# A change to a kernel

A Trainium2 kernel in raw Bass. Each change is traced through the code before it is run; then its result is given, and at the end why.

## The inputs

From the reference program:

~~~python
D_MODEL = 1024
BATCH = 1
SEQ = 512
DEPTH = 1
HEAD_DIM = 64
ATTN_SCALE = HEAD_DIM ** -0.5
QBLK = 128
A_HEADS = 8
A_LATENT = 128
IDX_HEADS = 8
IDX_DIM = 64
IDX_SCALE = (IDX_HEADS * IDX_DIM) ** -0.5
TOPK_MAX = 256
B_HEADS = 4
C_GROUPS = ((128, 1), (512, 4), (2048, 16))
C_HEADS_PER_GROUP = 4
C_HEADS = C_HEADS_PER_GROUP * len(C_GROUPS)
N_BUCKETS = 32
MAX_DISTANCE = 2048
N_BIAS_HEADS = A_HEADS + B_HEADS + C_HEADS
D_FF = -(-8 * D_MODEL // (3 * 256)) * 256
N_BRANCH = 3
IN_SPLITS = (A_HEADS * HEAD_DIM, A_LATENT, IDX_HEADS * IDX_DIM, IDX_DIM, IDX_HEADS,
             B_HEADS * 2 * HEAD_DIM, B_HEADS * 2 * HEAD_DIM, B_HEADS * 2 * HEAD_DIM,
             C_HEADS * HEAD_DIM, C_HEADS * HEAD_DIM, C_HEADS * HEAD_DIM,
             D_MODEL, D_MODEL, D_MODEL)
IN_WIDTH = sum(IN_SPLITS)
EPS = 1e-6
kernel_name = 'hybrid_dsa_diff_dilated_gated_block'
_drawn_inputs = setup_inputs
def setup_inputs(seed: int = 0) -> dict:
    key = jax.random.key(seed)
    ks = jax.random.split(key, 24)
    f32 = jnp.float32
    nrm = lambda k, shape, s: jax.random.normal(k, shape, f32) * s
    gain = lambda k, shape: 1.0 + 0.02 * jax.random.normal(k, shape, f32)
    L, D = DEPTH, D_MODEL
    return {
        'x': nrm(ks[0], (BATCH, SEQ, D), 1.0),
        'c': nrm(ks[1], (BATCH, D), 1.0),
        'w_ada': nrm(ks[2], (L, D, 6 * D), D ** -0.5),
        'b_ada': nrm(ks[3], (L, 6 * D), 0.02),
        'g_norm1': gain(ks[4], (L, D)),
        'w_in': nrm(ks[5], (L, D, IN_WIDTH), D ** -0.5),
        'w_uk': nrm(ks[6], (L, A_HEADS, HEAD_DIM, A_LATENT), HEAD_DIM ** -0.5),
        'w_uv': nrm(ks[7], (L, A_HEADS, A_LATENT, HEAD_DIM), A_LATENT ** -0.5),
        'g_kv': gain(ks[8], (L, A_LATENT)),
        'lam_q1': nrm(ks[9], (L, HEAD_DIM), 0.1),
        'lam_k1': nrm(ks[10], (L, HEAD_DIM), 0.1),
        'lam_q2': nrm(ks[11], (L, HEAD_DIM), 0.1),
        'lam_k2': nrm(ks[12], (L, HEAD_DIM), 0.1),
        'g_subln': gain(ks[13], (L, 2 * HEAD_DIM)),
        'w_branch_a': nrm(ks[14], (L, A_HEADS * HEAD_DIM, D), (A_HEADS * HEAD_DIM) ** -0.5),
        'w_branch_b': nrm(ks[15], (L, B_HEADS * 2 * HEAD_DIM, D), (B_HEADS * 2 * HEAD_DIM) ** -0.5),
        'w_branch_c': nrm(ks[16], (L, C_HEADS_PER_GROUP * HEAD_DIM, D), (C_HEADS_PER_GROUP * HEAD_DIM) ** -0.5),
        'w_out': nrm(ks[17], (L, D, D), D ** -0.5),
        'g_norm2': gain(ks[18], (L, D)),
        'w_gate_up': nrm(ks[19], (L, D, 2 * D_FF), D ** -0.5),
        'w_down': nrm(ks[20], (L, D_FF, D), D_FF ** -0.5),
        'rel_bias': nrm(ks[21], (N_BUCKETS, N_BIAS_HEADS), 0.5),
        'g_final': gain(ks[22], (D,)),
    }
def setup_inputs(seed=0):
    import zlib
    import numpy as np
    out = dict(_drawn_inputs(seed))
    spreads = {}
    factors = {'g_norm1': 4.097,
     'g_kv': 8.0,
     'lam_q1': 22.987,
     'lam_k1': 34.566,
     'lam_k2': 40.128,
     'g_subln': 28.778,
     'g_norm2': 4.641,
     'g_final': 8.138,
     'lam_q2': 8.0}
    for name, (base, spread) in spreads.items():
        noise = np.random.default_rng([zlib.crc32(name.encode()), seed]).standard_normal(out[name].shape)
        drawn = base * np.exp(spread * noise) if base else spread * noise
        out[name] = __import__('jax').numpy.asarray(drawn.astype(out[name].dtype))
    for name, factor in factors.items():
        out[name] = (out[name] * factor).astype(out[name].dtype)
    return out
~~~

## The kernel

This version passes the check below. Parts that the changes do not touch are left out, as marked.

~~~python
from contextlib import ExitStack
import concourse.bass as bass
from concourse import mybir
F32 = mybir.dt.float32
F32R = mybir.dt.float32r
ALU = mybir.AluOpType
ACT = mybir.ActivationFunctionType
P = 128
D = 1024
S = 512
KT = D // P
NBLK = S // P
DH = 64
A_H, B_H, C_H = 8, 4, 4
DFF = 2816
FT = DFF // P
CW = 256
TOPK = 128
EPS = 1e-6
ATTN_SCALE = DH ** -0.5
IDX_SCALE = (8 * 64) ** -0.5
LAM_INIT = 0.8 - 0.6
BIG = 1e30
UNSEEN = -3.0e38
TAKEN = -3.4e38
COL_AQ, COL_AKV, COL_IQ, COL_IKW = 0, 512, 640, 1152
COL_BQ, COL_BK, COL_BV = 1224, 1736, 2248
COL_CQ, COL_CK, COL_CV = 2760, 3528, 4296
COL_Z = 5064
W_AB, W_C0, W_C1 = 640, 384, 256
FL_AB = 0
# ... lines 32 to 34 left out
FL_W = FL_C2 + 4 * W_C1
ROW_AB, ROW_C0, ROW_C1, ROW_C2, ROW_W = 0, 640, 1024, 1280, 1536
CH_A, CH_CQK, CH_CV, CH_BQK, CH_BV, CH_Z, CH_OUT, CH_GU, CH_DN, CH_END = 0, 6, 12, 14, 18, 20, 40, 44, 66, 78
TL_A, TL_CQK, TL_CV, TL_ATT = 0, 14, 26, 30
MIX_C1, MIX_A, MIX_B, N_MIX = 16, 32, 64, 80
N_STEP = 88
STEP_OC = 49
Z_STEPS = (66, 69, 72, 76, 80, 84)
NL_RING, NLB_RING = 4, 7
def transposed_upto(v):
    return min(v - 3 if v < MIX_B else v - 2, N_MIX - 1)
def multiplied_upto(v):
    return min((v - 3 if v < MIX_B else v - 2) - 1, N_MIX - 1)
def transposes_at(v):
    return range(max(transposed_upto(v - 1) + 1, 0), transposed_upto(v) + 1)
def products_at(v):
    return range(max(multiplied_upto(v - 1) + 1, 0), multiplied_upto(v) + 1)
def subs_of(v):
    return [v] if v < MIX_B else [MIX_B + 2 * (v - MIX_B), MIX_B + 2 * (v - MIX_B) + 1]
def mix_of(k):
    return k if k < MIX_B else MIX_B + (k - MIX_B) // 2
def blk_of(v):
    return v // 4 if v < MIX_A else v % 4
def width_of(v):
    if v < MIX_C1:
        return P if v < 4 else 2 * P
    if v < MIX_A:
        return 2 * P
    return P * (v % 4 + 1)
def index_steps(t):
    return range(4 * (t - 7), 4 * (t - 7) + 4) if t < 10 else range(12 + 3 * (t - 10), 15 + 3 * (t - 10))
def qlat_at(v):
    return (v - 30) // 4 if 30 <= v < 62 and (v - 30) % 4 == 0 else None
def uv_after(p):
    return (p - 36) // 4 if 36 <= p <= 64 and p % 4 == 0 else None
def ob_at(v):
    return (v - 73) // 4 if 73 <= v <= 85 and (v - 73) % 4 == 0 else None
def dense_at(v):
    if v < MIX_A:
        return ("bqk", v // 4), range(2 * (v % 4), 2 * (v % 4) + 2)
    n, part = divmod(v - MIX_A - 2, 4)
    if 0 <= n < 8 and part < 3:
        return ("bv", n), (range(0, 3), range(3, 6), range(6, 8))[part]
    for n, v0 in enumerate(Z_STEPS):
        if v0 <= v < v0 + 3:
            return ("z", n), (range(0, 3), range(3, 6), range(6, 8))[v - v0]
    return None
def dense_ending_at(v):
    d = dense_at(v)
    return d[0] if d is not None and KT - 1 in d[1] else None
def chunk_starting_at(v):
    return {0: 14, 8: 15, 16: 16, 24: 17, MIX_A + 2: 18, MIX_A + 18: 19, Z_STEPS[0]: 20, Z_STEPS[2]: 21,
            Z_STEPS[4]: 22}.get(v)
def attention_tiles():
    names = []
    for v in range(N_STEP):
        if qlat_at(v) is not None:
            names.append(("qlat", qlat_at(v)))
        if dense_at(v) is not None and 0 in dense_at(v)[1]:
            names.append(dense_at(v)[0])
        for p in products_at(v):
            if uv_after(p) is not None:
                names.append(("uv", uv_after(p)))
        if v == STEP_OC:
            names += [("oc", 0), ("oc", 1)]
        if ob_at(v) is not None:
            names.append(("ob", ob_at(v)))
    return {n: TL_ATT + t for t, n in enumerate(names)}
ATT_TILE = attention_tiles()
TL_Z = TL_ATT + len(ATT_TILE)
TL_OUT = TL_Z + 42
def tile_z(g):
    return TL_Z + 6 + 12 * (g - 1) if g else TL_Z
def chunk_z(g):
    return CH_Z + 5 * g
TL_GU = TL_OUT + 8
TL_DN = TL_GU + 44
assert TL_Z % 2 == 0
def use(n, i=0, per=0):
    assert per % 2 == 0
    return n % 2, n // 2 + (per // 2) * i
def hybrid_block(nc, a, out):
    ctx = ExitStack()
    def place(name, at_kb, shape, dt=F32):
        return nc.alloc_sbuf_tensor_at(name, shape, dt, offset=16512 + int(at_kb * 1024))
    def sem(name):
        return ctx.enter_context(nc.semaphore(name))
    with ctx:
# ... lines 123 to 131 left out
        R = 84.5
# ... lines 133 to 143 left out
        ada1_sum = [place(f"ada1_sum{g}", R + 103 + 4 * g, [P, D]) for g in range(2)]
        aq_T = place("aq_T", R + 0, [P, 4, S])
        kv_T = place("kv_T", R + 8, [P, S])
        kv_nat = place("kv_nat", R + 10, [P, NBLK, P])
        score = place("score", R + 12, [P, 1152])
# ... lines 149 to 156 left out
        cv = place("cv", R + 57, [P, NBLK, 3 * CW])
        bqk = place("bqk", R + 69, [P, 8, S])
        bv = place("bv", R + 85, [P, NBLK, 2 * CW])
        nl = [place(f"nl{b}", R + 17 + 2 * b, [P, S]) for b in range(NL_RING)]
        w_uk = place("w_uk_sb", R + 25, [P, 4, P])
# ... lines 162 to 165 left out
        oa_lo = place("oa_lo", R + 41, [P, 4, S], F32R)
        ob_hi = place("ob_hi", R + 49, [P, 4, S], F32R)
        ob_lo = place("ob_lo", R + 57, [P, 4, S], F32R)
        oc_hi = place("oc_hi", R + 93, [P, 2, S], F32R)
        oc_lo = place("oc_lo", R + 97, [P, 2, S], F32R)
        o_near = place("o_near", R + 101, [P, NBLK, CW])
        o_far = place("o_far", R + 105, [P, NBLK, CW + 8])
        tab = [place(f"tab{b}", R + 109.25 + 2 * b, [P, S]) for b in range(2)]
        tab_near = place("tab_near", R + 109.25, [P, C_H, 2 * P])
        tab_far = place("tab_far", R + 113.25, [P, C_H, 2 * P])
        tm = [place(f"tm{b}", R + 113.25 + 2 * b, [P, S]) for b in range(2)]
        qlat = [place(f"qlat{b}", R + 117.25 + 2 * b, [P, S]) for b in range(2)]
        nlb = [place(f"nlb{b}", R + 113.25 + 2 * b, [P, S]) for b in range(3)]
        w_uv = place("w_uv_sb", R + 121.25, [P, A_H, DH])
        mg_lo = place("mg_lo", R + 0, [P, KT, S], F32R)
        z0 = place("z0", R + 0, [P, 6, S])
        ada3 = place("ada3", 0, [P, KT, D])
        ada3_sum = place("ada3_sum", R + 21, [P, D])
        sig_a = place("sig_a", R + 17, [P, 2, S])
        sig_b = place("sig_b", R + 21, [P, 2, S])
        mg = place("mg", R + 25, [P, 2, S])
        gate_t = place("gate_t", R + 29, [P, 2, S])
        ada2_sum = place("ada2_sum", R + 101, [P, D])
        ada2 = [place(f"ada2_{b}", R + 105 + 8 * b, [P, 2, D]) for b in range(2)]
        mg_hi = place("mg_hi", R + 69, [P, KT, S], F32R)
# ... lines 191 to 207 left out
        def col(n):
            taken[0] += n
            assert taken[0] <= 768
            return cst[:, taken[0] - n:taken[0]]
# ... lines 212 to 224 left out
        def bank(name):
            return ctx.enter_context(nc.psum_tensor(name, [P, S], F32))
# ... lines 227 to 231 left out
        row_dram = nc.dram_tensor("row_flat", [1, FL_W], F32, kind="Internal").ap()
        rep_dram = nc.dram_tensor("row_copies", [P, FL_W], F32, kind="Internal").ap()
        far_dram = nc.dram_tensor("far_rows", [S, CW + 8], F32, kind="Internal").ap()
# ... lines 235 to 341 left out
        def wait_tile_made(eng, t, i=0, per=0):
            b, k = use(t, i, per)
            eng.wait_ge(tile_made[b], k + 1)
        def out_bank(b, half_):
            return [[s_ps[0], s_ps[1], o_ps[0], o_ps[1]], [t_ps[1], tile_ps[0], tile_ps[1], s_ps[0]]][half_][b]
        def xt_bank(kt):
            return [s_ps[0], s_ps[1], t_ps[0], t_ps[1]][kt % 4]
        def wait_tile_out(eng, t):
            b, k = use(t)
            eng.wait_ge(tile_out[b], k + 1)
        def nl_of(k):
            if k < MIX_B:
                return nl[k % NL_RING], (k - NL_RING if k >= NL_RING else None)
            j = k - MIX_B
            b = (nlb + nl)[j % NLB_RING]
            if j < 3:
                return b, None
            return b, (MIX_B - 7 + j if j < 7 else mix_of(k - NLB_RING))
        def table_of(v):
            w = width_of(v)
            if v < MIX_C1:
                return tab_near[:, v % 4, 2 * P - w:2 * P]
            if v < MIX_A:
                return tab_far[:, v % 4, :]
            return tab[(v // 4) % 2][:, S - w:S]
        w_in = a["w_in"][0]
        def cols(c0, n):
            return w_in[:, c0:c0 + n].rearrange("(k p) n -> p k n", p=P)
# ... lines 370 to 372 left out
            def load(n, parts):
                s, k = use(n)
                if k:
                    sp.wait_ge(w_split[s], k)
                for kt, c0, src in parts:
                    sp.dma_start(w_raw[s][:, 0:kt, c0:c0 + src.shape[2]], src).then_inc(w_loaded[s], 16)
                    n_loaded[s] += 1
# ... lines 380 to 410 left out
            def branch_cols(name, g):
                return a[name][0][:, g * CW:(g + 1) * CW].rearrange("(k p) n -> p k n", p=P)
            def toeplitz(f0, pitch, n_rows, w):
                dims = [[FL_W - 1, P]] + ([[pitch, n_rows]] if n_rows > 1 else []) + [[1, w]]
                return bass.AP(tensor=rep_dram.tensor, offset=f0 + P - 1, ap=dims)
# ... lines 416 to 450 left out
            def load_ada2(n, j):
                if j < 2:
                    sp.wait_ge(mod_made, n + 2)
                else:
                    sp.wait_ge(ada2_added, 8 * n + 2 * (j - 1))
                sp.dma_start(ada2[j % 2][:], a["w_ada"][0][2 * j * P:2 * (j + 1) * P, (n + 2) * D:(n + 3) * D]
                             .rearrange("(k p) n -> p k n", p=P)).then_inc(ada2_in[j % 2], 16)
# ... lines 458 to 471 left out
            def load_main(n, src):
                s, k = use(n)
                sp.wait_ge(w_split[s], k)
                sp.dma_start(w_raw[s][:, 0:src.shape[0] // P, :], src.rearrange("(k p) n -> p k n", p=P)) \
                    .then_inc(w_loaded[s], 16)
# ... lines 477 to 519 left out
            def power(n, dst, src, w):
                pool.wait_ge(pow_in, n)
                pool.tensor_tensor(dst, src, half[:, 0:w], ALU.pow).then_inc(pow_out, 1)
# ... lines 523 to 533 left out
            def mask_table(v):
                h, i = divmod(v - MIX_A, 4)
                if i == 0:
                    return
                w = width_of(v)
                off = P * i * (i + 1) // 2 - P
                pool.wait_ge(tab_in[h % 2], 16 * (h // 2 + 1))
                pool.wait_ge(mask_ready, 1)
                pool.wait_ge(shifted, max(v - 1, MIX_A))
                pool.tensor_tensor(tm[v % 2][:, 0:w], table_of(v), score[:, off:off + w], ALU.add) \
                    .then_inc(masked, 1)
# ... lines 545 to 560 left out
            def add_squares(m, total, src, made):
                pool.wait_ge(made, m + 1)
                n = 2 + 2 * (total + m)
                if m:
                    pool.tensor_tensor(sq_t[:], src, src, ALU.mult).then_inc(pool_seq, 1)
                    pool.wait_ge(pool_seq, n + 1)
                    pool.tensor_tensor(sq_acc[:], sq_acc[:], sq_t[:], ALU.add).then_inc(pool_seq, 1)
                else:
                    pool.tensor_tensor(sq_acc[:], src, src, ALU.mult).then_inc(pool_seq, 2)
                pool.wait_ge(pool_seq, n + 2)
# ... lines 571 to 585 left out
        def _(pe):
            def chunk_ready(n, i=0, per=0):
                s, k = use(n, i, per)
                pe.wait_ge(w_split[s], k + 1)
                return s
            def tile_start(t, i=0, per=0):
                b, k = use(t, i, per)
                if t >= 2:
                    pe.wait_ge(tile_out[b], k)
                return b
            def project(s, t, x_hi, x_lo, kts, m0, mw=P, i=0, per=0, first=True, last=True, ready=None):
                b = tile_start(t, i, per) if first else use(t, i, per)[0]
                for n, (kw, kx) in enumerate(kts):
# ... lines 599 to 609 left out
            def project_two(n, t, i=0, per=0, tper=0, mw=(P, P), x=(h_hi, h_lo), kts=straight, ready=None):
                s = chunk_ready(n, i, per)
                for m in range(2):
                    project(s, t + m, *x, kts, m * P, mw[m], i, tper, ready=None if m else ready)
            def mod_columns(sums, n, m0, i=0):
                for m in range(n):
                    mm = pe.matmul(mod_ps[:, bass.ds(m0 + m + 8 * i, 1)], sums[:, m * P:(m + 1) * P], ones[:, 0:1],
                                   start=True, stop=True)
                mm.then_inc(mod_made, 1)
# ... lines 619 to 622 left out
            for j in range(3):
                pe.matmul([t_ps[0], t_ps[1], s_ps[1]][j][0:24, :], relb[:, :], onehot[:, j * S:(j + 1) * S],
                          start=True, stop=True).then_inc(pe0, 1)
            pe.wait_ge(x_scaled, NBLK)
            pe.wait_ge(brow_out, 3)
# ... lines 628 to 639 left out
            def index_scores(n):
                h, i = n // 3, n % 3 + 1
                if n >= 4:
                    pe.wait_ge(idx_relu, n - 3)
                ps = [s_ps[0], s_ps[1], t_ps[0], t_ps[1]][n % 4]
                pe.matmul(ps[:, 0:P * (i + 1)], iq_split[:, h, i * P:(i + 1) * P],
                          ik_hi[:, 0:P * (i + 1)], start=True, stop=False)
                pe.matmul(ps[:, 0:P * (i + 1)], iq_split[:, h, i * P:(i + 1) * P],
                          ik_lo[:, 0:P * (i + 1)], start=False, stop=True).then_inc(idx_made, 1)
            s = chunk_ready(3)
            project(s, 6, h_hi, h_lo, straight, 0)
# ... lines 651 to 683 left out
            def turn_values(m):
                wait_tile_out(pe, TL_CV + m)
                if m >= 2:
                    pe.wait_ge(cv_copied, m - 1)
                for r in range(NBLK):
                    mm = pe.transpose(t_ps[m % 2][:, r * P:(r + 1) * P], pt[m % 2][:, r * P:(r + 1) * P], ident[:])
                mm.then_inc(cv_turned, 1)
# ... lines 691 to 699 left out
            def near(t, h):
                return cqk[DH * (h % 2):DH * (h % 2) + DH, t + h // 2, :]
            def scores(k):
                v = mix_of(k)
                w, i = width_of(v), blk_of(v)
                if k >= 2:
                    pe.wait_ge(shifted, k - 1)
                ps = s_ps[k % 2]
                if v < MIX_C1:
                    h = v % 4
                    mm = pe.matmul(ps[:, 0:w], near(0, h)[:, i * P:(i + 1) * P],
                                   near(6, h)[:, (i + 1) * P - w:(i + 1) * P], start=True, stop=True)
                elif v < MIX_A:
                    h, r = v % 4, (v - MIX_C1) // 4
                    for g in range(2):
                        mm = pe.matmul(ps[:, g * P:(g + 1) * P], near(2 + 2 * g, h)[:, r * P:(r + 1) * P],
                                       near(8 + 2 * g, h)[:, r * P:(r + 1) * P], start=True, stop=True)
                elif v < MIX_B:
                    h = (v - MIX_A) // 4
                    if i == 0:
                        wait_tile_out(pe, ATT_TILE["qlat", h])
                    mm = pe.matmul(ps[:, 0:w], qlat[h % 2][:, i * P:(i + 1) * P], kv_T[:, 0:w], start=True, stop=True)
                else:
                    h, m = (v - MIX_B) // 4, k % 2
                    mm = pe.matmul(ps[:, 0:w], bqk[DH * m:DH * m + DH, h, i * P:(i + 1) * P],
                                   bqk[DH * m:DH * m + DH, 4 + h, 0:w], start=True, stop=True)
                mm.then_inc(scores_made, 1)
            def transpose_probs(v):
                if v < MIX_A:
                    pe.wait_ge(exped, v + 1)
                elif v < MIX_B:
                    pe.wait_ge(normed, v - MIX_A + 1)
                else:
                    pe.wait_ge(mixed, v - MIX_B + 1)
# ... lines 734 to 739 left out
            def times_values(v):
                if v == MIX_B:
                    wait_tile_out(pe, ATT_TILE["bv", 6])
                    wait_tile_out(pe, ATT_TILE["bv", 7])
                pe.wait_ge(pt_ready, v + 1)
                g = v // 4
                if v % 4 == 0 and g >= 2:
                    if v < MIX_A + 8:
                        pe.wait_ge(o_read[g % 2], g // 2)
                    elif v < MIX_B + 8:
                        pe.wait_ge(olat_in, g - 2 - MIX_A // 4 + 1)
                    else:
                        pe.wait_ge(ob_scaled, g - 2 - MIX_B // 4 + 1)
                o, p_t, nj = o_ps[g % 2], pt[v % 2], width_of(v) // P
                for j in range(nj):
                    p_j, flags = p_t[:, j * P:(j + 1) * P], dict(start=j == 0, stop=j == nj - 1)
                    if v < MIX_C1:
                        h, i = v % 4, v // 4
                        mm = pe.matmul(o[:, h * DH:(h + 1) * DH], p_j, cv[:, i + 1 - nj + j, h * DH:(h + 1) * DH],
                                       **flags)
                    elif v < MIX_A:
                        h, r = v % 4, (v - MIX_C1) // 4
                        c0 = CW * (1 + j) + h * DH
                        mm = pe.matmul(o[:, h * DH:(h + 1) * DH], p_j, cv[:, r, c0:c0 + DH], **flags)
                    elif v < MIX_B:
                        i = v % 4
                        mm = pe.matmul(o[:, i * P:(i + 1) * P], kv_nat[:, j, :], p_j, **flags)
                    else:
                        h, i = (v - MIX_B) // 4, v % 4
                        mm = pe.matmul(o[:, i * P:(i + 1) * P], p_j, bv[:, j, h * P:(h + 1) * P], **flags)
                if v % 4 == 3:
                    mm.then_inc(o_made[g % 2], 1)
                else:
                    mm.then_inc(pt_used, 1)
            def latent_queries(h):
                b = tile_start(ATT_TILE["qlat", h])
                if h == 0:
                    pe.wait_ge(wu_in, 32)
                d0 = DH * (h % 2)
                pe.matmul(tile_ps[b][:], w_uk[d0:d0 + DH, h // 2, :], aq_T[d0:d0 + DH, h // 2, :],
                          start=True, stop=True).then_inc(tile_made[b], 1)
            def up_values(h):
                b = tile_start(ATT_TILE["uv", h])
                pe.wait_ge(olat_in, h + 1)
                pe.matmul(tile_ps[b][0:DH, :], w_uv[:, h, :], olat[:], start=True, stop=True) \
                    .then_inc(tile_made[b], 1)
            def transpose_c(t):
                b = tile_start(ATT_TILE["oc", t])
                pe.wait_ge(oc_mixed, NBLK)
                for r in range(NBLK):
                    mm = pe.transpose(tile_ps[b][:, r * P:(r + 1) * P], o_near[:, r, t * P:(t + 1) * P], ident[:])
                mm.then_inc(tile_made[b], 1)
            def transpose_b(h):
                b = tile_start(ATT_TILE["ob", h])
                pe.wait_ge(ob_scaled, h + 1)
                for r in range(NBLK):
                    mm = pe.transpose(tile_ps[b][:, r * P:(r + 1) * P], olat[:, r * P:(r + 1) * P], ident[:])
                mm.then_inc(tile_made[b], 1)
            def project_z(v):
                if chunk_starting_at(v) is not None:
                    chunk_ready(chunk_starting_at(v))
                (_, n), kts = dense_at(v)
                project((CH_Z + n // 2) % 2, ATT_TILE["z", n], h_hi, h_lo, [(k, k) for k in kts], n % 2 * P,
                        first=0 in kts, last=KT - 1 in kts)
            def project_b(v):
                if chunk_starting_at(v) is not None:
                    chunk_ready(chunk_starting_at(v))
                (kind, n), kts = dense_at(v)
                t = ATT_TILE[kind, n]
                if kind == "bqk":
                    project((CH_BQK + n // 2) % 2, t, h_hi, h_lo, [(k, k) for k in kts], n % 2 * P,
                            first=0 in kts, last=KT - 1 in kts)
                    return
                s, r = (CH_BV + n // 4) % 2, n % 4
                b = tile_start(t) if 0 in kts else t % 2
                for kt in kts:
                    hh, hl = h_hi[:, kt, r * P:(r + 1) * P], h_lo[:, kt, r * P:(r + 1) * P]
                    pe.matmul(tile_ps[b][:, 0:CW], hh, w_hi[s][:, kt, :], start=kt == 0, stop=False)
                    pe.matmul(tile_ps[b][:, 0:CW], hh, w_lo[s][:, kt, :], start=False, stop=False)
                    mm = pe.matmul(tile_ps[b][:, 0:CW], hl, w_hi[s][:, kt, :], start=False, stop=kt == KT - 1)
                if KT - 1 in kts:
                    mm.then_inc(tile_made[b], 1)
            pe.wait_ge(idx_relu, 24)
            pe.wait_ge(kv_ready, 1)
            for v in range(N_STEP):
                if qlat_at(v) is not None:
                    latent_queries(qlat_at(v))
                if v == MIX_B:
                    wait_tile_out(pe, ATT_TILE["bqk", 6])
                    wait_tile_out(pe, ATT_TILE["bqk", 7])
                if v < MIX_A:
                    if v % 2 == 0:
                        scores(v)
                        scores(v + 1)
                elif v < N_MIX:
                    for k in subs_of(v):
                        scores(k)
                if dense_at(v) is not None:
                    if dense_at(v)[0][0] == "z":
                        project_z(v)
# ... lines 840 to 847 left out
                for p in products_at(v):
                    times_values(p)
                    if uv_after(p) is not None:
                        up_values(uv_after(p))
                if v == STEP_OC:
                    transpose_c(0)
                    transpose_c(1)
                if ob_at(v) is not None:
                    transpose_b(ob_at(v))
            four, of_c = straight[0:4], [(4, 0), (5, 1)]
            project_two(chunk_z(0) + 3, TL_Z + 0, x=(oa_hi, oa_lo), kts=four)
            wait_tile_out(pe, ATT_TILE["ob", 2])
            wait_tile_out(pe, ATT_TILE["ob", 3])
            project_two(chunk_z(0) + 4, TL_Z + 2, x=(ob_hi, ob_lo), kts=four)
            project_two(chunk_z(0) + 4, TL_Z + 4, x=(oc_hi, oc_lo), kts=of_c)
            for g in range(1, 4):
                ch, tl = chunk_z(g), tile_z(g)
                project_two(ch + 0, tl + 0)
                project_two(ch + 1, tl + 2, x=(oa_hi, oa_lo), kts=four)
# ... lines 867 to 883 left out
            def sum_squares(n):
                pe.wait_ge(squared, n)
                for r in range(NBLK):
                    pe.matmul(t_ps[0][:, 8 * r:8 * r + 1], sq_acc[:, r * P:(r + 1) * P], ones[:, 0:1],
                              start=r == 0, stop=False)
                pe.wait_ge(last_sq, n)
                for r in range(NBLK):
                    mm = pe.matmul(t_ps[0][:, 8 * r:8 * r + 1], sq_last[:, r * P:(r + 1) * P], ones[:, 0:1],
                                   start=False, stop=r == NBLK - 1)
                mm.then_inc(ssq_made, 1)
# ... lines 894 to 913 left out
            def untranspose(half_):
                for b in range(NBLK):
                    if half_ == 1 and b == NBLK - 1:
                        pe.wait_ge(o_done[0], 1)
                    for j in range(4):
                        mm = pe.transpose(out_bank(b, half_)[:, j * P:(j + 1) * P],
                                          x2g[:, 4 * half_ + j, b * P:(b + 1) * P], ident[:])
                    mm.then_inc(ot_made[half_], 1)
# ... lines 922 to 927 left out
        def _(act):
            def make_hi(n, t_before, i=0, per=0, tper=0, used=None, kt=KT):
                s, k = use(n, i, per)
                act.wait_ge(w_loaded[s], (k + 1) * 16 + (16 if s == 0 and n >= 2 else 0))
                if used is not None:
                    act.wait_ge(dn_used, used)
                elif t_before is not None:
                    wait_tile_made(act, t_before, i, tper)
                nc.scalar.activation(w_hi[s][:, 0:kt, :], w_raw[s][:, 0:kt, :], ACT.Copy).then_inc(w_hi_made[s], 1)
            def evacuate(t, dst, scale=1.0, i=0, per=0, width=S, parts=P):
                wait_tile_made(act, t, i, per)
                b = t % 2
                nc.scalar.activation(dst, tile_ps[b][0:parts, 0:width], ACT.Copy, scale=scale) \
                    .then_inc(tile_out[b], 1)
# ... lines 942 to 953 left out
            for j, ps in enumerate((t_ps[0], t_ps[1], s_ps[1])):
                act.wait_ge(pe0, j + 2)
                act.activation(brow[:, j * S:(j + 1) * S], ps[0:24, :], ACT.Copy).then_inc(brow_out, 1)
            for kt in range(KT):
                act.wait_ge(xt_made, kt + 1)
# ... lines 959 to 966 left out
            def query_hi(t):
                wait_tile_made(act, t)
                act.activation(iq_split[0:DH, 2 * t, :], tile_ps[t % 2][0:DH, :], ACT.Copy)
                act.activation(iq_split[DH:P, 2 * t + 1, :], tile_ps[t % 2][DH:P, :], ACT.Copy).then_inc(iq_hi_made, 1)
# ... lines 971 to 982 left out
            def index_relu(n):
                w = P * (n % 3 + 2)
                act.wait_ge(idx_made, n + 1)
                if n >= 4:
                    act.wait_ge(idx_added, n - 3)
                act.activation(relu_t[n % 4][:, 0:w], [s_ps[0], s_ps[1], t_ps[0], t_ps[1]][n % 4][:, 0:w], ACT.Relu) \
                    .then_inc(idx_relu, 1)
# ... lines 990 to 1009 left out
            def evacuate_residues(t, dst, scale=1.0):
                wait_tile_made(act, t)
                nc.scalar.activation(dst.rearrange("p (r t) -> p r t", r=4),
                                     tile_ps[t % 2][:].rearrange("p (t r) -> p r t", r=4), ACT.Copy, scale=scale) \
                    .then_inc(tile_out[t % 2], 1)
            for i in range(3):
                for j, scale in enumerate((-ATTN_SCALE, 1.0)):
                    make_hi(CH_CQK + 2 * i + j + 1, TL_CQK + 4 * i + 2 * j - 1)
                    for m in range(2):
                        t, dst = TL_CQK + 4 * i + 2 * j + m, cqk[:, 2 * i + 6 * j + m, :]
                        if i == 0:
                            evacuate(t, dst, scale)
                        else:
                            evacuate_residues(t, dst, scale)
            def copy_turned(m):
                act.wait_ge(cv_turned, m + 1)
                act.activation(cv[:, :, CW + m * P:CW + (m + 1) * P],
                               t_ps[m % 2][:].rearrange("p (r c) -> p r c", r=4), ACT.Copy).then_inc(cv_copied, 1)
# ... lines 1028 to 1038 left out
            def exponentials(k):
                act.wait_ge(shifted, k + 1)
                b = nl_of(k)[0][:, 0:width_of(mix_of(k))]
                act.activation(b, b, ACT.Exp, bias=negmax[:, k:k + 1], scale=-1.0,
                               accum_out=expsum[:, k:k + 1]).then_inc(exped, 1)
            def copy_transposed(v):
                w = width_of(v)
                act.wait_ge(transposed, v + 1)
                if v >= 2:
                    u = v - 2
                    if u % 4 == 3:
                        act.wait_ge(o_made[u // 4 % 2], u // 4 // 2 + 1)
                    else:
                        act.wait_ge(pt_used, u + 1 - (u + 1) // 4)
                act.activation(pt[v % 2][:, 0:w], t_ps[v % 2][:, 0:w], ACT.Copy).then_inc(pt_ready, 1)
            def split_hi(name, dst, parts=P, scale=1.0):
                t = ATT_TILE[name]
                wait_tile_made(act, t)
                act.activation(dst, tile_ps[t % 2][0:parts, :], ACT.Copy, scale=scale).then_inc(att_hi, 1)
            for v in range(N_STEP):
                if v and dense_ending_at(v - 1) is not None:
                    kind, n = dense_ending_at(v - 1)
                    if kind == "z":
                        evacuate(ATT_TILE["z", n], z0[:, n, :])
                    elif kind == "bqk":
                        evacuate(ATT_TILE["bqk", n], bqk[:, n // 2 // 2 * 2 + n // 2 % 2 * 4 + n % 2, :],
                                 1.0 if n // 2 % 2 else -ATTN_SCALE)
                    else:
                        evacuate(ATT_TILE["bv", n], bv[:, n % 4, n // 4 * CW:(n // 4 + 1) * CW], width=CW)
                for p in products_at(v - 1):
                    if uv_after(p) is not None:
                        h = uv_after(p)
                        d0 = DH * (h % 2)
                        split_hi(("uv", h), oa_hi[d0:d0 + DH, h // 2, :], DH)
                if v < N_MIX:
                    for k in subs_of(v):
                        exponentials(k)
                if v == 0:
                    copy_turned(3)
                if v and chunk_starting_at(v - 1) is not None:
                    n = chunk_starting_at(v - 1)
                    before = {14: TL_CV + 3, 18: ATT_TILE["bqk", 7], 19: ATT_TILE["bv", 3], 20: ATT_TILE["bv", 7],
                              21: ATT_TILE["z", 1], 22: ATT_TILE["z", 3]}
                    make_hi(n + 1, before[n] if n in before else ATT_TILE[dense_at(v - 2)[0]],
                            kt=4 if n + 1 == chunk_z(0) + 3 else KT)
                if qlat_at(v) is not None:
                    h = qlat_at(v)
                    evacuate(ATT_TILE["qlat", h], qlat[h % 2][:])
                if v == 42:
                    act.wait_ge(c_dif_made, 1)
                    act.activation(c_exp2, c_dif, ACT.Exp).then_inc(c_exped, 1)
                for t in transposes_at(v):
                    copy_transposed(t)
                for p in products_at(v):
                    if MIX_A <= p < MIX_B and p % 4 == 3:
                        g = p // 4
                        act.wait_ge(o_made[g % 2], g // 2 + 1)
                        if p > MIX_A + 3:
                            wait_tile_made(act, ATT_TILE["uv", (p - MIX_A) // 4 - 1])
                        act.activation(olat[:], o_ps[g % 2][:], ACT.Copy).then_inc(olat_in, 1)
                    if MIX_B <= p and p % 4 == 3:
                        g, h = p // 4, (p - MIX_B) // 4
                        act.wait_ge(o_made[g % 2], g // 2 + 1)
                        if h:
# ... lines 1103 to 1107 left out
                if v == STEP_OC:
                    split_hi(("oc", 0), oc_hi[:, 0, :])
                    split_hi(("oc", 1), oc_hi[:, 1, :])
                if ob_at(v) is not None:
                    split_hi(("ob", ob_at(v)), ob_hi[:, ob_at(v), :], scale=g_sub_s)
            def gates(t0, dst, after):
                for m in range(2):
                    wait_tile_out(act, after + m)
                    wait_tile_made(act, t0 + m)
                    act.activation(dst[:, m, :], tile_ps[(t0 + m) % 2][:], ACT.Sigmoid) \
                        .then_inc(tile_out[(t0 + m) % 2], 1)
            def merge_hi(g):
                for m in range(2):
                    n = 2 * g + m
                    act.wait_ge(merged, n + 1)
                    act.activation(mg_hi[:, n, :], mg[:, m, :], ACT.Copy).then_inc(mg_hi_made, 1)
            act.wait_ge(wc_in, 16)
            make_hi(chunk_z(0) + 4, ATT_TILE["z", 5], kt=6)
            for n in range(6):
                wait_tile_out(act, ATT_TILE["z", n])
                act.activation(z0[:, n, :], z0[:, n, :], ACT.Sigmoid).then_inc(sig0_made, 1)
            make_hi(chunk_z(1), TL_Z + 1)
            merge_hi(0)
            for g in range(1, 4):
                ch, tl = chunk_z(g), tile_z(g)
                make_hi(ch + 1, tl - 1, kt=4)
                gates(tl + 0, sig_a, tl - 2)
# ... lines 1135 to 1187 left out
        def _(dve):
            steps = [0]
            def link(ins):
                steps[0] += 1
                ins.then_inc(dve_seq, 1)
                dve.wait_ge(dve_seq, steps[0])
            def make_lo(n, i=0, per=0, kt=KT):
                s, k = use(n, i, per)
                dve.wait_ge(w_hi_made[s], k + 1)
                dve.tensor_tensor(w_lo[s][:, 0:kt, :], w_raw[s][:, 0:kt, :], w_hi[s][:, 0:kt, :].bitcast(F32),
                                  ALU.subtract) \
                    .then_inc(w_split[s], 1)
# ... lines 1200 to 1245 left out
            def query_lo(t):
                dve.wait_ge(iq_hi_made, t + 1)
                for h, (d0, d1) in ((2 * t, (0, DH)), (2 * t + 1, (DH, 0))):
                    ins = dve.tensor_tensor(iq_split[d1:d1 + DH, h, :], tile_ps[t % 2][d0:d0 + DH, :],
                                            iq_split[d0:d0 + DH, h, :].bitcast(F32), ALU.subtract)
                ins.then_inc(tile_out[t % 2], 1)
# ... lines 1252 to 1265 left out
            def index_add(n):
                h, i = n // 3, n % 3 + 1
                c0, w = blocks[i]
                acc = score[:, c0:c0 + w]
                dve.wait_ge(idx_relu, n + 1)
                if h:
                    dve.wait_ge(idx_added, n - 2)
                dve.scalar_tensor_tensor(out=acc, in0=relu_t[n % 4][:, 0:w], scalar=i_w[:, 8 * i + h:8 * i + h + 1],
                                         in1=acc if h else seen[:, S - w:S], op0=ALU.mult, op1=ALU.add) \
                    .then_inc(idx_added, 1)
# ... lines 1276 to 1316 left out
            dve.wait_ge(kvt_made, 1)
            dve.tensor_copy(kv_T[:], o_ps[1][:]).then_inc(kv_ready, 1)
            assert TOPK == 8 * 4 * (3 + 1)
            with dve.Fori(0, 3) as i:
# ... lines 1321 to 1330 left out
            def shift(k):
# ... lines 1332 to 1339 left out
                if MIX_A <= v < MIX_B:
# ... lines 1341 to 1344 left out
                    else:
                        dve.wait_ge(tab_in[h % 2], 16 * (h // 2 + 1))
                elif v >= MIX_B and v % 4 == 0:
                    h = (v - MIX_B) // 4 + A_H
                    dve.wait_ge(tab_in[h % 2], 16 * (h // 2 + 1))
                b, before = nl_of(k)
                if before is not None:
                    dve.wait_ge(transposed, before + 1)
                dve.tensor_tensor_reduce(out=b[:, 0:w], in0=s_ps[k % 2][:, 0:w], in1=table, scale=1.0, scalar=3e38,
                                         op0=ALU.add, op1=ALU.min, accum_out=negmax[:, k:k + 1]) \
                    .then_inc(shifted, 1)
            def split_lo(n, name, dst, hi, parts=P, scale=None):
                t = ATT_TILE[name]
                dve.wait_ge(att_hi, n + 1)
                src = tile_ps[t % 2][0:parts, :]
                if scale is None:
                    dve.tensor_tensor(dst, src, hi.bitcast(F32), ALU.subtract).then_inc(tile_out[t % 2], 1)
                else:
                    dve.scalar_tensor_tensor(out=dst, in0=src, scalar=scale, in1=hi.bitcast(F32), op0=ALU.mult,
                                             op1=ALU.subtract).then_inc(tile_out[t % 2], 1)
            n_split = 0
            for v in range(N_STEP):
                if v < N_MIX:
                    shift(subs_of(v)[0])
                for p in products_at(v - 1):
                    if uv_after(p) is not None:
                        h = uv_after(p)
                        d0 = DH * (h % 2)
                        split_lo(n_split, ("uv", h), oa_lo[d0:d0 + DH, h // 2, :], oa_hi[d0:d0 + DH, h // 2, :], DH)
                        n_split += 1
                if v >= 2 and chunk_starting_at(v - 2) is not None:
                    n = chunk_starting_at(v - 2) + 1
                    make_lo(n, kt=4 if n == chunk_z(0) + 3 else KT)
                if MIX_A <= v - 1 < MIX_B:
                    dve.wait_ge(exped, v)
                    dve.reciprocal(recip[:, v - 1:v], expsum[:, v - 1:v]).then_inc(recip_made, 1)
                if MIX_B <= v - 1 < N_MIX:
                    k0, k1 = subs_of(v - 1)
                    dve.wait_ge(exped, k1 + 1)
                    dve.reciprocal(recip[:, k0:k1 + 1], expsum[:, k0:k1 + 1]).then_inc(recip_made, 1)
                if MIX_B <= v < N_MIX:
                    shift(subs_of(v)[1])
                if MIX_B <= v - 1 < N_MIX:
                    k0, k1 = subs_of(v - 1)
                    w = width_of(v - 1)
                    dve.wait_ge(normed, v - MIX_A)
                    b0, b1 = nl_of(k0)[0][:, 0:w], nl_of(k1)[0][:, 0:w]
                    dve.scalar_tensor_tensor(out=b0, in0=b0, scalar=recip[:, k0:k0 + 1], in1=b1, op0=ALU.mult,
                                             op1=ALU.add).then_inc(mixed, 1)
                for p in products_at(v):
                    if p < MIX_A and p % 4 == 3:
                        g = p // 4
                        dve.wait_ge(o_made[g % 2], g // 2 + 1)
                        dst = o_near[:, g, :] if g < 4 else o_far[:, g - 4, 0:CW]
                        dve.tensor_copy(dst, o_ps[g % 2][:, 0:CW]).then_inc(o_read[g % 2], 1)
                        if g == 7:
                            dve.wait_ge(exped, MIX_A)
                            dve.tensor_copy(o_far[:, :, CW:CW + 4],
                                            negmax[:, 16:32].rearrange("p (r h) -> p r h", h=4))
                            dve.tensor_copy(o_far[:, :, CW + 4:CW + 8],
                                            expsum[:, 16:32].rearrange("p (r h) -> p r h", h=4)) \
                                .then_inc(far_packed, 1)
                def by_head(x):
                    return x.rearrange("p (b h) -> p b h", h=4)
# ... lines 1409 to 1434 left out
                h = (v - 71) // 4
                if v >= 71 and (v - 71) % 4 == 0 and h < B_H:
                    dve.wait_ge(ob_sq, 4 * h + 4)
                    cols4 = ms_b[:, 4 * h:4 * h + 4]
                    dve.tensor_scalar(cols4, cols4, EPS, None, ALU.add).then_inc(pow_in, 1)
                h = (v - 72) // 4
                if v >= 72 and (v - 72) % 4 == 0 and h < B_H:
                    g = MIX_B // 4 + h
                    dve.wait_ge(pow_out, 3 + h)
                    if h == 0:
                        wait_tile_made(dve, ATT_TILE["uv", A_H - 1])
                    else:
                        wait_tile_made(dve, ATT_TILE["ob", h - 1])
                    for i in range(NBLK):
                        ins = dve.tensor_scalar(olat[:, i * P:(i + 1) * P], o_ps[g % 2][:, i * P:(i + 1) * P],
# ... lines 1450 to 1460 left out
            def product(t, dst, gate):
                wait_tile_made(dve, t)
                dve.tensor_tensor(dst, tile_ps[t % 2][:], gate, ALU.mult).then_inc(tile_out[t % 2], 1)
            def add_ada2(n, j):
                b = j % 2
                dve.wait_ge(ada2_in[b], 32 * n + 16 * (j // 2 + 1))
                for k in range(2 * j, 2 * j + 2):
                    if k:
                        dve.wait_ge(ada2_added, 8 * n + k)
                        dve.scalar_tensor_tensor(out=ada2_sum[:], in0=ada2[b][:, k % 2, :], scalar=c_act[:, k:k + 1],
                                                 in1=ada2_sum[:], op0=ALU.mult, op1=ALU.add).then_inc(ada2_added, 1)
                    else:
                        dve.wait_ge(mod_made, n + 2)
                        dve.tensor_scalar(ada2_sum[:], ada2[b][:, 0, :], c_act[:, 0:1], None, ALU.mult) \
                            .then_inc(ada2_added, 1)
            def merge_lo(g):
                for m in range(2):
                    n = 2 * g + m
                    dve.wait_ge(mg_hi_made, n + 1)
                    dve.tensor_tensor(mg_lo[:, n, :], mg[:, m, :], mg_hi[:, n, :].bitcast(F32), ALU.subtract) \
                        .then_inc(mg_split, 1)
            def merge_two(g):
                for m in range(2):
                    dve.wait_ge(tile_out[m], use(tile_z(g) + (8 if g else 2) + m)[1] + 1)
                    dve.tensor_tensor(mg[:, m, :], mg[:, m, :], gate_t[:, m, :], ALU.add).then_inc(gate_seq, 1)
            def merge_three(g, t0, gate):
                for m in range(2):
                    dve.wait_ge(gate_seq, 2 * g + m + 1)
                    product(t0 + m, gate_t[:, m, :], gate[:, m, :])
                for m in range(2):
                    wait_tile_out(dve, t0 + m)
                    dve.tensor_tensor(mg[:, m, :], mg[:, m, :], gate_t[:, m, :], ALU.add).then_inc(merged, 1)
                merge_lo(g)
# ... lines 1494 to 1530 left out
            def add_ada3(k):
                if k % 2 == 0:
                    dve.wait_ge(ada3_in[k // 2], 16)
                if k:
                    dve.wait_ge(ada3_added, k)
                    dve.scalar_tensor_tensor(out=ada3_sum[:], in0=ada3[:, k, :], scalar=c_act[:, k:k + 1],
                                             in1=ada3_sum[:], op0=ALU.mult, op1=ALU.add).then_inc(ada3_added, 1)
                else:
                    dve.tensor_scalar(ada3_sum[:], ada3[:, 0, :], c_act[:, 0:1], None, ALU.mult) \
                        .then_inc(ada3_added, 1)
# ... lines 1541 to 1549 left out
            def mean_square(n):
                dve.wait_ge([x1_made, x2_made][n - 1], KT)
                dve.tensor_tensor(sq_last[:], x1[:, KT - 1, :], x1[:, KT - 1, :], ALU.mult).then_inc(last_sq, 1)
                dve.wait_ge(ssq_made, n)
                sums = t_ps[0][:, 0:8 * NBLK].rearrange("p (r e) -> p r e", e=8)[:, :, 0]
                dve.tensor_scalar(ms_n, sums, 1.0 / D, EPS, ALU.mult, ALU.add).then_inc(pow_in, 1)
# ... lines 1556 to 1600 left out
_INS = ["x", "c", "w_ada", "b_ada", "g_norm1", "w_in", "w_uk", "w_uv", "g_kv", "lam_q1", "lam_k1", "lam_q2", "lam_k2",
# ... lines 1602 to 1606 left out
    def bucket(dist):
        n = np.maximum(dist, 0)
        nf = np.maximum(n, 1).astype(np.float32)
        large = 16 + (np.log(nf / np.float32(16)) / np.float32(math.log(2048 / 16)) * np.float32(16)).astype(np.int32)
        return np.where(n < 16, n, np.minimum(large, 31))
    hot = np.zeros((33, ROW_W), np.float32)
    def fill(c0, dist, seen, step=1):
        for j, (d, ok) in enumerate(zip(dist, seen)):
            hot[bucket(d * step) if ok else 32, c0 + j] = -1.0 if ok else BIG
# ... lines 1616 to 1623 left out
def kernel(**inputs):
# ... lines 1625 to 1630 left out
    for name in _INS + ["bucket_onehot"]:
        x = bias_onehot() if name == "bucket_onehot" else _np.ascontiguousarray(inputs[name])
        arrays[f"in_{name}_dram"] = x
        args[name] = nc.dram_tensor(f"in_{name}_dram", x.shape, _mybir.dt.from_np(x.dtype), kind="ExternalInput").ap()
    out = nc.dram_tensor("out_0_dram", (1, S, D), F32, kind="ExternalOutput").ap()
# ... lines 1636 to 1639 left out
~~~

## The check

Each version is built for the chip and then run in the instruction-level simulator with its race detector on. The run must end, and the outputs must be finite and agree with the reference within bounds. A version can fail by a data race, a semaphore race, a deadlock, NaN or inf, wrong values, a read of memory that it has not written, or a refusal by the build. The simulator fills memory that was never written with NaN and refuses most reads of bytes that still belong to an earlier tile.

## Change 1, to the kernel above

~~~diff
--- before.py
+++ after.py
@@ -64,9 +64,9 @@
 def index_steps(t):
     return range(4 * (t - 7), 4 * (t - 7) + 4) if t < 10 else range(12 + 3 * (t - 10), 15 + 3 * (t - 10))
 def qlat_at(v):
-    return (v - 30) // 4 if 30 <= v < 62 and (v - 30) % 4 == 0 else None
+    return {30: (0,), 34: (1,), 37: (2, 3), 45: (4, 5), 53: (6, 7)}.get(v, ())
 def uv_after(p):
-    return (p - 36) // 4 if 36 <= p <= 64 and p % 4 == 0 else None
+    return (p - 37) // 4 if 37 <= p <= 65 and p % 4 == 1 else None
 def ob_at(v):
     return (v - 73) // 4 if 73 <= v <= 85 and (v - 73) % 4 == 0 else None
 def dense_at(v):
@@ -88,8 +88,8 @@
 def attention_tiles():
     names = []
     for v in range(N_STEP):
-        if qlat_at(v) is not None:
-            names.append(("qlat", qlat_at(v)))
+        for h in qlat_at(v):
+            names.append(("qlat", h))
         if dense_at(v) is not None and 0 in dense_at(v)[1]:
             names.append(dense_at(v)[0])
         for p in products_at(v):
@@ -175,6 +175,7 @@
         tab_far = place("tab_far", R + 113.25, [P, C_H, 2 * P])
         tm = [place(f"tm{b}", R + 113.25 + 2 * b, [P, S]) for b in range(2)]
         qlat = [place(f"qlat{b}", R + 117.25 + 2 * b, [P, S]) for b in range(2)]
+        qlat.append(aq_T[:, 0, :])
         nlb = [place(f"nlb{b}", R + 113.25 + 2 * b, [P, S]) for b in range(3)]
         w_uv = place("w_uv_sb", R + 121.25, [P, A_H, DH])
         mg_lo = place("mg_lo", R + 0, [P, KT, S], F32R)
@@ -718,7 +719,7 @@
                     h = (v - MIX_A) // 4
                     if i == 0:
                         wait_tile_out(pe, ATT_TILE["qlat", h])
-                    mm = pe.matmul(ps[:, 0:w], qlat[h % 2][:, i * P:(i + 1) * P], kv_T[:, 0:w], start=True, stop=True)
+                    mm = pe.matmul(ps[:, 0:w], qlat[h % 3][:, i * P:(i + 1) * P], kv_T[:, 0:w], start=True, stop=True)
                 else:
                     h, m = (v - MIX_B) // 4, k % 2
                     mm = pe.matmul(ps[:, 0:w], bqk[DH * m:DH * m + DH, h, i * P:(i + 1) * P],
@@ -822,8 +823,8 @@
             pe.wait_ge(idx_relu, 24)
             pe.wait_ge(kv_ready, 1)
             for v in range(N_STEP):
-                if qlat_at(v) is not None:
-                    latent_queries(qlat_at(v))
+                for h in qlat_at(v):
+                    latent_queries(h)
                 if v == MIX_B:
                     wait_tile_out(pe, ATT_TILE["bqk", 6])
                     wait_tile_out(pe, ATT_TILE["bqk", 7])
@@ -1058,12 +1059,10 @@
             for v in range(N_STEP):
                 if v and dense_ending_at(v - 1) is not None:
                     kind, n = dense_ending_at(v - 1)
-                    if kind == "z":
-                        evacuate(ATT_TILE["z", n], z0[:, n, :])
-                    elif kind == "bqk":
+                    if kind == "bqk":
                         evacuate(ATT_TILE["bqk", n], bqk[:, n // 2 // 2 * 2 + n // 2 % 2 * 4 + n % 2, :],
                                  1.0 if n // 2 % 2 else -ATTN_SCALE)
-                    else:
+                    elif kind == "bv":
                         evacuate(ATT_TILE["bv", n], bv[:, n % 4, n // 4 * CW:(n // 4 + 1) * CW], width=CW)
                 for p in products_at(v - 1):
                     if uv_after(p) is not None:
@@ -1081,12 +1080,14 @@
                               21: ATT_TILE["z", 1], 22: ATT_TILE["z", 3]}
                     make_hi(n + 1, before[n] if n in before else ATT_TILE[dense_at(v - 2)[0]],
                             kt=4 if n + 1 == chunk_z(0) + 3 else KT)
-                if qlat_at(v) is not None:
-                    h = qlat_at(v)
-                    evacuate(ATT_TILE["qlat", h], qlat[h % 2][:])
+                for h in qlat_at(v):
+                    evacuate(ATT_TILE["qlat", h], qlat[h % 3][:, :])
                 if v == 42:
                     act.wait_ge(c_dif_made, 1)
                     act.activation(c_exp2, c_dif, ACT.Exp).then_inc(c_exped, 1)
+                if dense_ending_at(v) is not None and dense_ending_at(v)[0] == "z":
+                    n = dense_ending_at(v)[1]
+                    evacuate(ATT_TILE["z", n], z0[:, n, :])
                 for t in transposes_at(v):
                     copy_transposed(t)
                 for p in products_at(v):
@@ -1372,9 +1373,12 @@
                         d0 = DH * (h % 2)
                         split_lo(n_split, ("uv", h), oa_lo[d0:d0 + DH, h // 2, :], oa_hi[d0:d0 + DH, h // 2, :], DH)
                         n_split += 1
-                if v >= 2 and chunk_starting_at(v - 2) is not None:
-                    n = chunk_starting_at(v - 2) + 1
-                    make_lo(n, kt=4 if n == chunk_z(0) + 3 else KT)
+                def next_lo():
+                    if v >= 2 and chunk_starting_at(v - 2) is not None:
+                        n = chunk_starting_at(v - 2) + 1
+                        make_lo(n, kt=4 if n == chunk_z(0) + 3 else KT)
+                if v < MIX_B:
+                    next_lo()
                 if MIX_A <= v - 1 < MIX_B:
                     dve.wait_ge(exped, v)
                     dve.reciprocal(recip[:, v - 1:v], expsum[:, v - 1:v]).then_inc(recip_made, 1)
@@ -1391,6 +1395,8 @@
                     b0, b1 = nl_of(k0)[0][:, 0:w], nl_of(k1)[0][:, 0:w]
                     dve.scalar_tensor_tensor(out=b0, in0=b0, scalar=recip[:, k0:k0 + 1], in1=b1, op0=ALU.mult,
                                              op1=ALU.add).then_inc(mixed, 1)
+                if v >= MIX_B:
+                    next_lo()
                 for p in products_at(v):
                     if p < MIX_A and p % 4 == 3:
                         g = p // 4
~~~

### Trace

1. The hunks in the diff's order.
 - `qlat_at` now returns tuples: 30:(0), 34:(1), 37:(2,3), 45:(4,5), 53:(6,7). `uv_after` moves from p = 36, 40, ..., 64 to p = 37, 41, ..., 65.
 - `attention_tiles` loops over the tuple, so the numbering and banks of `tile_ps` change.
 - `qlat` gains a third slot, `aq_T[:, 0, :]`.
 - `scores` reads `qlat[h % 3]`.
 - The PE loop calls `latent_queries(h)` for each head of the tuple.
 - ACT: the z evacuation leaves the start of step v+1.
 - ACT: `qlat` evacuations loop and write `qlat[h % 3]`; the z evacuation now stands in step v, before `copy_transposed`.
 - DVE: `make_lo` is wrapped in `next_lo`, called in the old place for v < 64.
 - DVE: for v >= 64, `next_lo` is called after the `mixed` instruction.

2. Third slot: does it overwrite live queries? Head 2 is evacuated at v = 37 into `aq_T[:, 0, :]`, which holds the queries of heads 0 and 1 (`h // 2` = 0). Their matmuls are issued at v = 30 and 34. The evacuation waits on `tile_made` of head 2's tile, a later matmul, and the Trainium skill (TensorE) states that matmuls complete in program order. Heads 2 and 3 read `aq_T[:, 1, :]`. The operand is fp32, [128, 512], written by ACT and read by PE in SBUF, so it is legal. `z0[:, 0, :]` shares those bytes, but it is written at v = 68, while head 5, the slot's last user, is read at v = 52 to 55. Closed.

3. Slot reuse. Head 3 goes to slot 0 at v = 37, and head 0 was read at 32 to 35. At v = 45, head 4 takes slot 1 (head 1, read 36 to 39) and head 5 takes slot 2 (head 2, read 40 to 43). At v = 53, head 6 takes slot 0 (head 3, read 44 to 47) and head 7 takes slot 1 (head 4, read 48 to 51). Each write follows a `tile_made` from a matmul issued after those reads. First uses at v = 40, 48 and 56 come later, with `wait_tile_out` at i == 0. Closed.

4. Product steps. For v < 64, `multiplied_upto(v)` is v - 4, so p = 37 falls in v = 41, p = 41 in v = 45, p = 45 in v = 49 and p = 49 in v = 53. At v = 64 the products are p = 60 and 61, giving uv 6. p = 65 falls in v = 68, giving uv 7. The old p = 44 fell in v = 48.

5. Tiles in order from v = 34, with a the bank of `qlat` 1: qlat1 (a), bv0 (b); v 37: qlat2 (a), qlat3 (b); v 38: bv1 (a); v 41: uv0 (b); v 42: bv2 (a); v 45: qlat4 (b), qlat5 (a), uv1 (b); v 46: bv3 (a); v 49: uv2 (b), oc0 (a), oc1 (b). The total count is unchanged, so `assert TL_Z % 2 == 0` still holds.

6. v = 37: does qlat3 wait on something that ACT reaches too late? It needs bv0 out. bv0 ends at v = 36, and ACT evacuates it at the very start of step 37, before anything that needs PE's step 37. Closed.

7. v = 45: uv1 takes the bank of qlat4. ACT evacuates qlat4 in step 45 after `exponentials(45)`, whose scores PE issues before its products. ACT does not need uv1 first. qlat5 needs bv2, which ends at v = 44 and is evacuated at the start of ACT's step 45. `olat_in` for uv1 comes from p = 39 in v = 43. Closed.

8. v = 49, which is `STEP_OC`. PE runs `times_values(45)`, `up_values(2)`, `transpose_c(0)`, `transpose_c(1)`. The last three start with `tile_start`, which waits `pe.wait_ge(tile_out[b], k)` with k = t // 2, so every earlier tile of that bank must be out.
 - uv2 needs uv1 out. ACT's `split_hi` and DVE's `split_lo` for uv1 stand in their steps 46, so it starts.
 - oc0 needs bv3 out. bv3 ends at v = 48 and is evacuated at the start of ACT's step 49, so it starts, given `oc_mixed`.
 - oc1 is two tiles after uv2, in the same bank, so it needs uv2 out.

9. Who empties uv2? The only increment of its `tile_out` is in `split_lo`, called through `for p in products_at(v - 1)`. `products_at(v - 1)` contains 45 only when v - 1 = 49, so both ACT's `split_hi(("uv", 2), ...)` and DVE's `split_lo` stand in step 50. In ACT's step 49, `products_at(48)` is p = 44, which no longer yields a uv.

10. Can ACT reach step 50? Its step 49 ends with `split_hi(("oc", 0), ...)` and `split_hi(("oc", 1), ...)`. The second runs `wait_tile_made(act, t)` for oc1, whose `tile_made` comes from the last transpose in `transpose_c(1)`. PE holds that behind `tile_out` of uv2. ACT waits on PE and PE waits on an increment that follows ACT's later work: a cycle.

11. Could a stray increment of `att_hi` free it? Before this point `att_hi` is 2 (uv0, uv1). oc0's split raises it to 3, the very value that uv2's `split_lo` would accept if it came before DVE's oc splits. DVE's step 50, however, begins with `shift(50)`. It reads `s_ps[0]` scores that PE issues only in step 50, after `transpose_c(1)`. The score wait inside `shift` is left out, as is the place of DVE's oc splits. If those are in step 49, the oc1 split needs `att_hi` 4 and stops there; if later, DVE needs scores that PE has not produced. No printed line lets DVE empty uv2 first.

12. In the old order uv2 was made at v = 48 and split at the start of ACT's step 49, before the oc splits. The new p offset crosses `STEP_OC`, which the diff leaves at 49.

13. Remaining places. `olat`: ACT's overwrite for p = 39 is in v = 43 and waits on uv0, made at v = 41; DVE's write at v = 72 waits on uv7, made at v = 68. The moved z evacuation at v = 68 waits for a tile that PE closes in step 68 before its transposes and products, so it forms no cycle. The moved `make_lo` for chunk 21 runs at v = 68 and is needed at 72; chunk 22 at 74, needed at 80. These close.

14. Weighing. The slot reuse and the late moves hold. The tile order at v = 49 makes a circular wait among PE, ACT and the uv2 split that does not depend on timing, and it is met before any of the z changes. The forecast is a deadlock at step 49.

Verdict before the run: it deadlocks (chance of passing: 3 in 100).

### Result

The version deadlocked.

~~~text
DeadlockException: Deadlock detected!
simulate(): machine quiescent with 12 timeline(s) still parked — deadlock:
  Core 0: ACT waits for PE, PE waits for ACT.
  The program has branches, so an instruction said to be still to come may never run.
  Core 0: ACT is stuck at I-5309 (Activation, kernel.py:1058): tile_made0 (Sem106) is 26 and must be >= 27. PE I-2318 (Matmult, kernel.py:791) would add 1, but comes 4 instructions after I-2314, where PE is stuck; 41 more instructions would add to it.
  Core 0: PE is stuck at I-2314 (EventSemaphore, just before kernel.py:791): tile_out0 (Sem108) is 25 and must be >= 26. ACT I-5338 (Activation, kernel.py:941) would add 1, but comes 17 instructions after I-5309, where ACT is stuck; 42 more instructions would add to it.
  Core 0: PL is stuck at I-570 (TensorScalarPtr, kernel.py:552): recip_made (Sem190) is 17 and must be >= 18. DVE I-6588 (Reciprocal, kernel.py:1384) would add 1, but comes 5 instructions after I-6580, where DVE is stuck; 30 more instructions would add to it.
  C
~~~

## Trying a fix

Steps 8 to 10 found it: ACT's `tile_made0` 26, not 27, is the oc1 split; PE's `tile_out0` 25, not 26, is `transpose_c(1)` lacking uv2. Only uv2 must return to p = 44, made at v = 48; p = 40 and 48 would strand the later of two `latent_queries`.

~~~diff
--- before.py
+++ after.py
@@ -67,5 +67,5 @@
     return {30: (0,), 34: (1,), 37: (2, 3), 45: (4, 5), 53: (6, 7)}.get(v, ())
 def uv_after(p):
-    return (p - 37) // 4 if 37 <= p <= 65 and p % 4 == 1 else None
+    return {37: 0, 41: 1, 44: 2, 49: 3, 53: 4, 57: 5, 61: 6, 65: 7}.get(p)
 def ob_at(v):
     return (v - 73) // 4 if 73 <= v <= 85 and (v - 73) % 4 == 0 else None
~~~

uv2 is made in step 48 after bv3's last part, and both halves of its split stand in step 49 before the oc splits, so oc1 gets its bank. `olat_in` for it comes from p = 43 at v = 47. No tile number changes. The paired queries keep uv1 and uv3 behind them. The remaining risk is a later fault in left-out lines, such as where DVE splits oc1 before qlat6 at v = 53; it looks small. Chance of passing: 88 in 100.

The patched version passed the check.

The run confirms that returning uv2 to step 48 suffices; it was not run on a chip. The patch cures the cycle without an added wait and gives up only uv2's later place. "Only uv2 must return" is too strong: no run tried another order, such as `transpose_c` after uv2 drains. Two points rest on left-out lines: the stranding at p = 40 and 48 rests on the score wait in `shift`, and DVE's split "before the oc splits" rests on the step in which DVE splits oc0 and oc1.

## Why change 1 failed

The deciding rule comes from the code: each engine's stream blocks at an unmet wait, so a tile's drain must not stand behind work that waits for the next tile of its bank. Before the change, uv at p = 44 protected the unchanged `STEP_OC` lines. The cycle needs no particular timing, so a chip would likely hang too (not run).

The trace in hindsight. The forecast was right, and steps 8 to 10 decided it. The recount gives uv2 as t = 50 and oc1 as t = 52, both in bank 0.

Step 11 rested partly on left-out lines, the score wait in `shift` and the place of DVE's oc splits. The first result confirms that DVE did not free the tile, but does not name its wait. The patched version keeps the third `qlat` slot and the moved z and `next_lo` work, so the closings in steps 2, 3 and 13 agree with a simulator pass; that settles nothing about a chip.

To carry over. When a schedule function shifts the step in which a double-buffered PSUM tile is made, list the tiles made in each step. For each tile, find the tile that used its bank before it, and check that no instruction that drains the earlier one stands behind a wait that only the new tile, or work that the producer issues after it, can meet. Look first at a step that makes three tiles, whose first and third share a bank.
